# A change to a kernel

A Trainium2 kernel in Tile. Each change is traced through the code before it is run; then its result is given, and at the end why.

## The inputs

From the reference program:

~~~python
D_MODEL = 1024
BATCH = 1
SEQ = 2048
DEPTH = 1
D_MIX = D_MODEL
S5_WIDTH = D_MIX // 4
S5_GROUP = 16
S5_GROUPS = S5_WIDTH // S5_GROUP
S5_STATE = 64
S5_MIN_DECAY = 1e-4
GLA_WIDTH = D_MIX // 2
GLA_HEADS = 4
GLA_DV = GLA_WIDTH // GLA_HEADS
GLA_DK = GLA_DV // 2
GLA_KEY_WIDTH = GLA_HEADS * GLA_DK
GLA_GATE_RANK = 16
GLA_TAU = 16.0
GLA_CHUNK = 64
LRU_WIDTH = D_MIX - S5_WIDTH - GLA_WIDTH
LRU_BLOCKS = 8
LRU_BLOCK = LRU_WIDTH // LRU_BLOCKS
LRU_CONV = 4
LRU_C = 8.0
D_FF = 4 * D_MODEL
DEEPNORM_ALPHA = (2 * DEPTH) ** 0.25
DEEPNORM_BETA = (8 * DEPTH) ** -0.25
LN_EPS = 1e-5
RMS_EPS = 1e-6
SPLIT_SIZES = (S5_WIDTH, GLA_KEY_WIDTH, GLA_KEY_WIDTH, GLA_WIDTH, GLA_WIDTH,
               GLA_GATE_RANK, LRU_WIDTH, LRU_WIDTH)
D_IN = sum(SPLIT_SIZES)
kernel_name = 'hymba_style_s5_gla_rglru_deepnorm'
_first_inputs = setup_inputs
_narrow_inputs = setup_inputs
~~~

The reference program's inputs, by name, type and shape:

~~~text
x: float32 [1, 2048, 1024]
ln_in_g: float32 [1024]
ln_in_b: float32 [1024]
w_in: float32 [1, 1024, 2320]
s5_lambda_re: float32 [1, 16, 64]
s5_lambda_im: float32 [1, 16, 64]
s5_log_dt: float32 [1, 16]
s5_b_re: float32 [1, 16, 64, 16]
s5_b_im: float32 [1, 16, 64, 16]
s5_c_re: float32 [1, 16, 16, 64]
s5_c_im: float32 [1, 16, 16, 64]
s5_d: float32 [1, 256]
s5_w_glu: float32 [1, 256, 256]
gla_w_gate_up: float32 [1, 16, 256]
gla_b_gate: float32 [1, 256]
gla_norm_g: float32 [1, 128]
lru_conv_w: float32 [1, 4, 256]
lru_conv_b: float32 [1, 256]
lru_w_r: float32 [1, 8, 32, 32]
lru_b_r: float32 [1, 256]
lru_w_i: float32 [1, 8, 32, 32]
lru_b_i: float32 [1, 256]
lru_lambda: float32 [1, 256]
w_out: float32 [1, 1024, 1024]
ln1_g: float32 [1, 1024]
ln1_b: float32 [1, 1024]
mlp_w1: float32 [1, 1024, 4096]
mlp_w2: float32 [1, 4096, 1024]
ln2_g: float32 [1, 1024]
ln2_b: float32 [1, 1024]
~~~

## The kernel

This version passes the check below. Parts that the changes do not touch are left out, as marked.

~~~python
import itertools
import math
from contextlib import ExitStack
import concourse.bass as bass
import concourse.tile as tile
from concourse import mybir
from concourse.masks import make_identity
from concourse._compat import with_exitstack
F32 = mybir.dt.float32
F32R = mybir.dt.float32r
I32 = mybir.dt.int32
AF = mybir.ActivationFunctionType
ALU = mybir.AluOpType
P = 128
SEQ = 2048
D = 1024
KD = D // P
DFF = 4096
ALPHA = 2.0 ** 0.25
LN_EPS = 1e-5
RMS_EPS = 1e-6
TAU_INV = 1.0 / 16.0
BLK = 512
NBLK = SEQ // BLK
C_U, C_Q, C_K, C_V, C_R, C_GZ, C_LX, C_LG = 0, 256, 512, 768, 1280, 1792, 1808, 2064
NCH = SEQ // 8
GLA_PERIOD = 8
BUDGET = 2.4
POOL_BUDGET = 2.2
NP = [384, 512, 0, 512, 512, 512]
DEBUG = True
# ... lines 32 to 39 left out
):
    nc = tc.nc
    S, T = nc.scalar, nc.tensor
    PSUM = bass.MemoryType.PSUM
    xf = x[0]
    of = out[0]
# ... lines 46 to 48 left out
        def __init__(self, eng):
            self.eng, self.cost = eng, 0.0
        def __getattr__(self, name):
            fn = getattr(self.eng, name)
            def call(*a, **k):
                n = 1
                for ap in a[:2]:
                    if hasattr(ap, "shape"):
                        n = max(n, math.prod(ap.shape[1:]))
                self.cost += 0.14 + n / 930.0
                return fn(*a, **k)
            return call
    V = Counted(nc.vector)
    G = Counted(nc.gpsimd)
    def load(dst, src):
        nc.sync.dma_start(dst, src)
    store = load
    def stt(E, o_, a, s, b, op0, op1, tmp=None):
        if E is V:
            V.scalar_tensor_tensor(o_, a, s, b, op0=op0, op1=op1)
        else:
            E.tensor_scalar(o_ if tmp is None else tmp, a, s, None, op0=op0)
            E.tensor_tensor(o_, o_ if tmp is None else tmp, b, op=op1)
    const = ctx.enter_context(tc.tile_pool(name="const", bufs=1))
    dram = ctx.enter_context(tc.tile_pool(name="dram", bufs=1, space=bass.MemoryType.DRAM))
    actp = ctx.enter_context(tc.tile_pool(name="actp", bufs=1))
    wp = ctx.enter_context(tc.tile_pool(name="wp", bufs=1))
    rowp = ctx.enter_context(tc.tile_pool(name="rowp", bufs=3))
    WST = 3
    wst = ctx.enter_context(tc.tile_pool(name="wst", bufs=WST))
    smallp = ctx.enter_context(tc.tile_pool(name="smallp", bufs=4))
    psp = ctx.enter_context(tc.tile_pool(name="psp", bufs=1, space=PSUM))
    PS_BUFS = {"mm": 3, "tp": 1, "gla": 3, "s5": 1}
    def psum(tag, shape, nm):
        return psp.tile(shape, F32, tag=tag, name=nm, bufs=PS_BUFS[tag])
    ring = ["mm", "gla", "mm", "gla", "mm", "gla", "s5"]
    ring_at = [0]
    def psum_any(shape, nm):
        ring_at[0] = (ring_at[0] + 1) % len(ring)
        return psum(ring[ring_at[0]], shape, nm)
    h_d = dram.tile([SEQ, D], F32, name="h_d")
    mix_d = dram.tile([KD, P, SEQ], F32, name="mix_d")
    u_d = dram.tile([SEQ, 256], F32, name="u_d")
    y_d = dram.tile([SEQ, 256], F32, name="y_d")
    toep_d = dram.tile([16, 16, P], F32, name="toep_d")
    s5w_d = dram.tile([P, 16, 5, P], F32, name="s5w_d")
    tab_d = dram.tile([64, 16, 2, NCH + 1], F32, name="tab_d")
    act = actp.tile([P, 2, KD, 2, BLK], F32R, name="act")
    def f(ap):
        return ap.bitcast(F32)
    def ln_gb(pool, g_ap, b_ap, nm):
        g_t = pool.tile([P, D], F32, tag="gb", name=f"g_{nm}", bufs=2)
        b_t = pool.tile([P, D], F32, tag="gb", name=f"b_{nm}", bufs=2)
        load(g_t, g_ap.partition_broadcast(P))
        load(b_t, b_ap.partition_broadcast(P))
        return g_t, b_t
    def ln_row(r, gb, nm, npool=0):
        st = smallp.tile([P, 2, 6], F32, tag="lnst", name=f"st_{nm}")
        for c in range(2):
            V.bn_stats(st[:, c, :], r[:, c * 512:(c + 1) * 512])
        mv = smallp.tile([P, 2], F32, tag="lnmv", name=f"mv_{nm}")
        V.bn_aggr(mv, st)
        rs = smallp.tile([P, 3], F32, tag="lnrs", name=f"rs_{nm}")
        V.tensor_scalar(rs[:, 0:1], mv[:, 1:2], LN_EPS, None, op0=ALU.add)
        G.tensor_tensor(rs[:, 1:2], rs[:, 0:1], mhalf_c, op=ALU.pow)
        if npool:
            c = slice(D - npool, D)
            stt(G, rs[:, 2:3], mv[:, 0:1], -1.0, rs[:, 1:2], ALU.mult, ALU.mult)
            S.activation(r[:, c], r[:, c], AF.Identity, scale=rs[:, 1:2], bias=rs[:, 2:3])
            G.tensor_tensor(r[:, c], r[:, c], gb[0][:, c], op=ALU.mult)
            G.tensor_tensor(r[:, c], r[:, c], gb[1][:, c], op=ALU.add)
        if npool < D:
            c = slice(0, D - npool)
            V.scalar_tensor_tensor(r[:, c], r[:, c], mv[:, 0:1], gb[0][:, c], op0=ALU.subtract, op1=ALU.mult)
            V.scalar_tensor_tensor(r[:, c], r[:, c], rs[:, 1:2], gb[1][:, c], op0=ALU.mult, op1=ALU.add)
    def rows_to_act(r, half, t, kh, nm, tag="tp"):
        tp = psum(tag, [P, 4, P], f"tp_{nm}_{kh}")
        for j in range(4):
            k = 4 * kh + j
            T.transpose(tp[:, j, :], r[:, k * P:(k + 1) * P], ident)
        hi = act[:, half, 4 * kh:4 * kh + 4, 0, t * P:(t + 1) * P]
        lo = act[:, half, 4 * kh:4 * kh + 4, 1, t * P:(t + 1) * P]
        S.activation(hi, tp, AF.Copy)
        V.tensor_tensor(lo, tp, f(hi), op=ALU.subtract)
    plan = []
    units = []
    class Unit:
        def __init__(self, shape, srcs, nm, extra):
            self.shape, self.srcs, self.nm, self.extra = shape, srcs, nm, extra
            self.first = len(plan)
            self.last = self.first
            self.st = self.tile = self.slot = None
            units.append(self)
    class Col:
        def __init__(self, nm, view, c0, w, nk, c1=None, w1n=0, extra=False):
            self.a = (nm, view, c0, w, nk, c1, w1n, extra)
            self.u = {}
        def get(self, i):
            nm, view, c0, w, nk, c1, w1n, extra = self.a
            if i not in self.u:
                ks = slice(i * nk, (i + 1) * nk)
                srcs = [((ALL, ALL, slice(0, w)), view[:, ks, c0:c0 + w])]
                if w1n:
                    srcs.append(((ALL, ALL, slice(w, w + w1n)), view[:, ks, c1:c1 + w1n]))
                self.u[i] = Unit([nk, w + w1n], srcs, f"{nm}_{i}", extra)
            return self.u[i]
    ALL = slice(None)
    def tick(us, pe, ev=None, pre=(), post=()):
        for u in us:
            u.last = len(plan)
        plan.append((us, pe, ev, list(pre), list(post)))
    def in_col(c0, w, nm, **kw):
        return Col(nm, w_in_v, c0, w, 512 // w, **kw)
    def mm3(ps, lhs, rhs, first, last):
        T.matmul(ps, lhs[0], rhs[0], start=first, stop=False)
        T.matmul(ps, lhs[0], rhs[1], start=False, stop=False)
        T.matmul(ps, lhs[1], rhs[0], start=False, stop=last)
    def add_T(col, half, nm, ev, bank=lambda nm: psum("mm", [P, BLK], nm), pre=((), ()), post=((), ())):
        box = {}
        def pe(i):
            if i == 0:
                box["ps"] = bank(f"pz_{nm}")
            un = col.get(i).tile
            for kk in range(4):
                k = 4 * i + kk
                mm3(box["ps"], (un[:, 0, kk, :], un[:, 1, kk, :]),
                    (act[:, half, k, 0, :], act[:, half, k, 1, :]), k == 0, k == KD - 1)
        tick([col.get(0)], lambda: pe(0), None, pre[0], post[0])
        tick([col.get(1)], lambda: pe(1), lambda: ev(box["ps"]), pre[1], post[1])
    def add_rows(col, half, t, n, nm, ev, pre=(), post=()):
        box = {}
        us = [col.get(i) for i in range(4)]
        def pe():
            ps = box["ps"] = psum("mm", [P, n], f"pr_{nm}")
            tk = slice(t * P, t * P + P)
            for i in range(4):
                for kk in range(2):
                    k = 2 * i + kk
                    mm3(ps, (act[:, half, k, 0, tk], act[:, half, k, 1, tk]),
                        (us[i].tile[:, 0, kk, :], us[i].tile[:, 1, kk, :]), k == 0, k == KD - 1)
        tick(us, pe, lambda: ev(box["ps"]), pre, post)
    def bind(fn, *a):
        return lambda *b: fn(*a, *b)
    stored = {}
    def mix_store(k, tok, src):
        n = src.shape[1]
        store(mix_d[k][:, tok:tok + n], src)
        stored[k, tok // BLK] = stored.get((k, tok // BLK), 0) + n
    def col2(ap, nm):
        t = const.tile([P, 2], F32, name=nm)
        load(t, ap.rearrange("(c p) -> p c", p=P))
        return t
    MAGIC = 12582912.0
    def exp_acc(dst, src, pool, nm, shape, E):
        a = [pool.tile(list(shape), F32, name=f"ea{i}_{nm}") for i in range(4)]
        ni = pool.tile(list(shape), I32, name=f"eai_{nm}")
# ... lines 205 to 221 left out
    def lru_loads():
# ... lines 223 to 229 left out
        cw = pr["cw"] = const.tile([P, 2, 4], F32, name="lcw")
        for ct in range(2):
            load(cw[:, ct, :], lru_conv_w[0][:, ct * P:(ct + 1) * P].rearrange("j p -> p j"))
        yield
        bd = pr["bd"] = const.tile([P, 2, 2, P], F32, name="lbd")
# ... lines 235 to 241 left out
    def lru_params():
        pr = lru["p"]
        lam = pr["lam"]
        e = const.tile([P, 2], F32, name="lru_e")
        w_ = const.tile([P, 8], F32, name="lru_w")
        V.tensor_scalar(w_[:, 0:2], lam, -1.0, None, op0=ALU.mult)
        V.tensor_tensor(w_[:, 2:4], lam, w_[:, 0:2], op=ALU.min)
        yield from exp_acc(e, w_[:, 2:4], const, "lru", (P, 2), V)
        yield
        V.tensor_scalar(w_[:, 4:6], e, 2.0, None, op0=ALU.add)
# ... lines 252 to 256 left out
        q_ = const.tile([P, 2], F32, name="lru_q")
# ... lines 258 to 262 left out
        c4 = const.tile([P, 2], F32, name="lru_c4")
# ... lines 264 to 267 left out
        c8n = const.tile([P, 2], F32, name="lru_c8n")
        V.tensor_scalar(c8n, c4, -2.0, None, op0=ALU.mult)
        pr["c8n"] = c8n
        carry = const.tile([P, 2], F32, name="lru_carry")
        V.memset(carry, 0.0)
        pr["carry"] = carry
    def gla_loads():
        pr = gla["p"]
        pr["bg"] = col2(gla_b_gate[0], "gbg")
        ng = pr["ng"] = const.tile([P, 1], F32, name="gng")
        load(ng, gla_norm_g[0].rearrange("(p o) -> p o", o=1))
        yield
        wgu = pr["wgu"] = const.tile([16, 256], F32, name="wgu")
        load(wgu, gla_w_gate_up[0])
        yield
    def s5_loads():
        for nm, src in (("lr", s5_lambda_re), ("li", s5_lambda_im)):
            t = s5[nm] = const.tile([P, 16], F32, name=f"s5_{nm}")
            for h in range(2):
                load(t[64 * h:64 * h + 64], src[0].rearrange("g p -> p g"))
            yield
        s5["dtb"] = const.tile([P, 16], F32, name="s5_dtb")
        load(s5["dtb"], s5_log_dt[0].partition_broadcast(P))
        yield
    def gla_params():
        pr = gla["p"] = {}
        cm = const.tile([P, 4, 64], F32, name="cmask")
# ... lines 295 to 297 left out
        mk = const.tile([P, 1, P], I32, name="mk")
        mf = const.tile([P, P], F32, name="mf")
# ... lines 300 to 307 left out
        for nm in ("qz", "kz", "kd", "sc"):
            pr[nm] = const.tile([P, 4, P], F32, name=f"gla_{nm}")
            G.memset(pr[nm], 0.0)
    s5 = {}
    def s5_tables(pool):
        def t16(nm):
            return pool.tile([P, 16], F32, name=f"s5_{nm}")
        def TT(o_, a, b, op):
            G.tensor_tensor(o_, a, b, op=op)
        lr, li, dtb, dt = s5["lr"], s5["li"], s5["dtb"], t16("dt")
        yield from exp_acc(dt, dtb, pool, "dt", (P, 16), G)
        G.tensor_scalar(lr, lr, -1e-4, None, op0=ALU.min)
        lrdt, th, mag = t16("lrdt"), t16("th"), t16("mag")
        TT(lrdt, lr, dt, ALU.mult)
        TT(th, li, dt, ALU.mult)
        yield
        yield from exp_acc(mag, lrdt, pool, "mag", (P, 16), G)
        yield
        n, r, z_, sp, cp = t16("n"), t16("r"), t16("z"), t16("sp"), t16("cp")
# ... lines 327 to 344 left out
        ni = pool.tile([P, 16], I32, name="s5_ni")
        b0 = pool.tile([P, 16], I32, name="s5_b0")
        b1 = pool.tile([P, 16], I32, name="s5_b1")
        sg = t16("sg")
        cs, sn = t16("cs"), t16("sn")
        yield "next"
# ... lines 351 to 356 left out
        V.tensor_scalar(b1, ni, 2, None, op0=ALU.bitwise_and)
        V.tensor_copy(sg, b1)
        V.tensor_scalar(sg, sg, -1.0, 1.0, op0=ALU.mult, op1=ALU.add)
        TT(sn, sn, sg, ALU.mult)
        G.tensor_scalar(n, n, 1.0, None, op0=ALU.add)
        yield "next"
        V.tensor_copy(ni, n)
        V.tensor_scalar(b1, ni, 2, None, op0=ALU.bitwise_and)
        V.tensor_copy(sg, b1)
        V.tensor_scalar(sg, sg, -1.0, 1.0, op0=ALU.mult, op1=ALU.add)
        TT(cs, cs, sg, ALU.mult)
        yield
        apr, api = s5["apr"], s5["api"]
# ... lines 370 to 407 left out
        lb = pool.tile([P, 8, 2, 17], F32, name="s5_lb")
        la = pool.tile([P, 8, 2, 17], F32, name="s5_la")
        wp_ = pool.tile([P, 8, 2, 8], F32, name="s5_wp")
        wq_ = pool.tile([P, 8, 2, 8], F32, name="s5_wq")
        for _ in range(3):
# ... lines 413 to 439 left out
        for g in range(8):
            tb4 = pool.tile([P, 2, NCH + 1], F32, tag="s5_tab", name="s5_tab")
            p_ = pool.tile([P, 16, 16], F32, tag="s5_p", name="s5_p")
            q_ = pool.tile([P, 16, 16], F32, tag="s5_q", name="s5_q")
# ... lines 444 to 465 left out
    def s5_operands(pool):
        def TT(o_, a, b, op):
            V.tensor_tensor(o_, a, b, op=op)
        fr, fi = s5["fr"], s5["fi"]
        b_1, b_2, tb = (pool.tile([P, 16, 16], F32, tag=f"x{i}", name=f"s5_b{i}") for i in range(3))
# ... lines 471 to 478 left out
        ct_ = pool.tile([P, 2, 2, P], F32, tag="x3", name="s5_cst")
# ... lines 480 to 494 left out
        TT(bb2, bb2, tb, ALU.subtract)
        tp = psum("s5", [P, 2, 2, P], "s5_ctp")
        for hf in range(2):
            for i in range(2):
                T.transpose(tp[:, hf, i, :], ct_[:, hf, i, :], ident)
        yield "next"
        for i, o_ in enumerate((s5["c1p"], s5["c2p"])):
            V.tensor_copy(o_.rearrange("p (h g) c -> p h (g c)", h=2), tp[:, :, i, :])
        c1p = s5["c1p"]
        V.tensor_scalar(c1p[64:128], c1p[64:128], -1.0, None, op0=ALU.mult)
        yield
    def s5_chunks(pool):
        def TT(o_, a, b, op):
            V.tensor_tensor(o_, a, b, op=op)
        bb1, bb2, c1p, c2p = s5["bb1"], s5["bb2"], s5["c1p"], s5["c2p"]
        apr, api = s5["apr"], s5["api"]
        dsk = pool.tile([16, 16], F32, name="s5_dsk")
        load(dsk, s5_d[0].rearrange("(g c) -> c g", c=16))
        ar3 = pool.tile([P, 3, P], F32, tag="x3", name="s5_ar3")
# ... lines 514 to 521 left out
        def over_c(t, gs, ds):
            return t[:, gs, ds].unsqueeze(3).to_broadcast(shp)
        def over_d(t, gs):
            return t[:, gs].unsqueeze(2).to_broadcast(shp)
        w5s = [gbin.tile([P, 2, 4, P], F32, tag="gb", name=f"s5_w5{i}", bufs=2) for i in range(2)]
# ... lines 527 to 532 left out
        for bt in range(8):
            gs = slice(2 * bt, 2 * bt + 2)
            w5 = w5s[bt % 2]
            xb, xc, xr = (pool.tile([P, 2, 8, 16], F32, tag=f"x{i}", name=f"s5_x{i}") for i in range(3))
# ... lines 537 to 547 left out
            yield "next"
            tp = psum("s5", [P, 2, 2, P], "s5_xtp")
            for j in range(2):
                T.transpose(tp[:, 0, j, :], xr[:, j].rearrange("p j c -> p (j c)"), ident)
            for j in range(2):
                g = 2 * bt + j
                T.matmul(tp[0:16, 1, j, 0:16], bb1[:, g, :], c1p[:, g, :], start=True, stop=True)
                T.matmul(tp[0:16, 1, j, 16:P], bb1[:, g, :], w5[:, j, 2, 0:P - 16], start=True, stop=True)
            yield "next"
            S.activation(w5[:, :, 0, :], tp[:, 0], AF.Copy)
            S.activation(w5[:, :, 1, 0:64], tp[:, 0, :, 64:128], AF.Copy, scale=-1.0)
            S.activation(w5[:, :, 1, 64:128], tp[:, 0, :, 0:64], AF.Copy)
            tf = pool.tile([16, 2, P], F32, tag="tf", name="s5_tf", bufs=2)
            S.activation(tf, tp[0:16, 1], AF.Copy)
            for j in range(2):
                g = 2 * bt + j
                V.scalar_tensor_tensor(tf[:, j, 0:16], ident[0:16, 0:16], dsk[:, g:g + 1],
                                       tf[:, j, 0:16], op0=ALU.mult, op1=ALU.add)
            late.append(bind(store, toep_d[:, gs], tf))
            late.append(bind(store, s5w_d[:, gs, 0:4], w5))
            yield
        yield "next"
# ... lines 570 to 577 left out
        def __setitem__(self, k, v):
            dict.__setitem__(self, k, v)
            if DEBUG:
                print("z", at["tick"] if k != "x" else 0, k)
    z = Log()
    late = []
    def wait(*keys):
        while not all(k in z for k in keys):
            yield
            yield
    def lru_work():
        pool = lpool
        pr = lru["p"]
        for sb in range(2):
            for ct in range(2):
                for b in (2 * sb, 2 * sb + 1):
                    yield from wait(("lx", b, ct))
                    nm = f"{b}_{ct}"
                    xl = z["lx", b, ct]
                    xc = pool.tile([P, BLK], F32, tag="l_xc", name=f"xc_{nm}")
                    S.activation(xc, xl[:, 3:3 + BLK], AF.Identity, scale=pr["cw"][:, ct, 3:4],
                                 bias=pr["cb"][:, ct:ct + 1])
                    for j in range(3):
                        V.scalar_tensor_tensor(xc, xl[:, j:j + BLK], pr["cw"][:, ct, j:j + 1], xc,
                                               op0=ALU.mult, op1=ALU.add)
                    yield
                    yield
                    yield
                    ps = psum("tp", [P, BLK], f"lps_{nm}_0")
                    T.matmul(ps, pr["bd"][:, ct, 0, :], xc, start=True, stop=True)
                    yield
                    rt = pool.tile([P, BLK], F32, tag="l_r", name=f"lr_{nm}")
                    S.activation(rt, ps, AF.Sigmoid, bias=pr["br"][:, ct:ct + 1])
                    yield
                    ps = psum("tp", [P, BLK], f"lps_{nm}_1")
                    T.matmul(ps, pr["bd"][:, ct, 1, :], xc, start=True, stop=True)
                    yield
                    gi = pool.tile([P, BLK], F32, tag="l_gi", name=f"lgi_{nm}")
                    pt = pool.tile([P, BLK], F32, tag="l_p", name=f"lp_{nm}")
                    S.activation(gi, ps, AF.Sigmoid, bias=pr["bi"][:, ct:ct + 1])
                    S.activation(pt, rt, AF.Tanh, scale=pr["c4"][:, ct:ct + 1])
                    S.activation(rt, rt, AF.Exp, scale=pr["c8n"][:, ct:ct + 1])
                    V.tensor_tensor(xc, xc, gi, op=ALU.mult)
                    yield
                    yield
                    S.activation(gi, pt, AF.Sqrt)
                    V.scalar_tensor_tensor(xc, rt, 1.0, xc, op0=ALU.add, op1=ALU.mult)
                    V.scalar_tensor_tensor(rt, rt, 1.0, pt, op0=ALU.add, op1=ALU.mult)
                    V.tensor_scalar(rt, rt, -1.0, 1.0, op0=ALU.mult, op1=ALU.add)
                    yield
                    yield
                    yield from wait(("lg", b, ct))
                    V.tensor_tensor(xc, xc, gi, op=ALU.mult)
                    V.tensor_tensor_scan(gi, rt, xc, pr["carry"][:, ct:ct + 1], op0=ALU.mult, op1=ALU.add)
                    V.tensor_copy(pr["carry"][:, ct:ct + 1], gi[:, BLK - 1:BLK])
                    V.tensor_tensor(gi, gi, z["lg", b, ct], op=ALU.mult)
                    late.append(bind(mix_store, 6 + ct, b * BLK, gi))
        z["lru"] = True
    gstate = {0: None, 1: None}
    def gla_unit(i, b, hp, s):
# ... lines 638 to 640 left out
        nm = f"{b}_{hp}_{s}"
        q, k, v, gzT = z["q", b, hp], z["k", b, hp], z["v", b, hp], z["gz", b]
        yield
        pg = psum("gla", [P, 256], f"pg_{nm}")
        T.matmul(pg, pr["wgu"][:, hp * P:hp * P + P], gzT[0:16, o:o + 256], start=True, stop=True)
        yield
        a_ = pool.tile([P, 256], F32, tag="g_a", name=f"ga_{nm}")
        b_ = pool.tile([P, 256], F32, tag="g_b", name=f"gb_{nm}")
        c_ = pool.tile([P, 256], F32, tag="g_c", name=f"gc_{nm}")
        d_ = pool.tile([P, 256], F32, tag="g_d", name=f"gd_{nm}")
# ... lines 651 to 666 left out
        dec = smallp.tile([P, 4], F32, tag="g_dec", name=f"dec_{nm}")
# ... lines 668 to 670 left out
        for dst, fac, src in ((qz, c_, q), (kz, d_, k)):
            for h in range(2):
                rows = slice(64 * h, 64 * h + 64)
                V.tensor_tensor(dst[rows, :, 64 * h:64 * h + 64],
                                src[rows, o:o + 256].rearrange("p (c i) -> p c i", i=64),
                                fac[rows].rearrange("p (c i) -> p c i", i=64), op=ALU.mult)
        z["gla_qk", i] = True
        yield
        yield
        yield
        ps = psum("gla", [P, 4, P], f"gps_{nm}")
        for c in range(4):
            T.matmul(ps[:, c, :], kz[:, c, :], qz[:, c, :], start=True, stop=True)
        kt = psum("gla", [P, 2, P], f"kt_{nm}")
        for t in range(2):
            T.transpose(kt[:, t, :], b_[:, t * P:t * P + P], ident)
        yield
        sc = pr["sc"]
        for par in range(2):
            for h in range(2):
                rows, cols = slice(64 * h, 64 * h + 64), slice(64 * par, 64 * par + 64)
                S.activation(kd[rows, :, par, rows], kt[cols, :, rows], AF.Copy)
        V.copy_predicated(sc, pr["mk"].to_broadcast([P, 4, P]), ps)
        yield
        up = psum("gla", [P, 4, P], f"up_{nm}")
        for c in range(4):
            T.matmul(up[:, c, :], pr["kd"][:, c, :], v[:, 4 * s + c, :], start=True, stop=True)
# ... lines 698 to 700 left out
        for c in range(4):
            states.append(st)
            ns = pool.tile([P, P], F32, tag="g_s", name=f"gs_{nm}_{c}", bufs=6)
            if st is None:
# ... lines 705 to 709 left out
        yield
        ov = psum("gla", [P, 4, P], f"ov_{nm}")
        for c in range(4):
            T.matmul(ov[:, c, :], sc[:, c, :], v[:, 4 * s + c, :], start=True, stop=states[c] is None)
# ... lines 714 to 717 left out
        ss = smallp.tile([P, 4], F32, tag="g_ss", name=f"ss_{nm}")
        on = pool.tile([P, 4, P], F32, tag="g_x", name=f"on_{nm}")
# ... lines 720 to 727 left out
        for _ in range(3):
            yield
        ot = psum("gla", [P, 4, P], f"ot_{nm}")
        for c in range(4):
            T.transpose(ot[:, c, :], on[:, c, :], ident)
        yield
        yield from wait(("r", b, hp, 0), ("r", b, hp, 1))
        mo = pool.tile([P, 2, 256], F32, tag="g_x", name=f"mo_{nm}")
        tok = b * BLK + o
        for h in range(2):
            V.scalar_tensor_tensor(mo[:, h, :].rearrange("p (c i) -> p c i", i=64), ot[:, :, 64 * h:64 * h + 64],
                                   pr["ng"], z["r", b, hp, h][:, o:o + 256].rearrange("p (c i) -> p c i", i=64),
                                   op0=ALU.mult, op1=ALU.mult)
            late.append(bind(mix_store, 2 + 2 * hp + h, tok, mo[:, h, :]))
        z["gla", i] = True
    def s5_load_u(sb, bt):
        uk = s5["pool"].tile([P, 8, 32], F32, tag="s_u", name=f"uk_{sb}_{bt}")
        load(uk, u_d[sb * 1024:sb * 1024 + 1024, 32 * bt:32 * bt + 32].rearrange("(k j) c -> k j c", j=8))
        return uk
    def s5_load_w(sb, bt):
        w5 = s5["pool"].tile([P, 2, 5, P], F32, tag="s_w5", name=f"w5_{sb}_{bt}", bufs=2)
        load(w5, s5w_d[:, 2 * bt:2 * bt + 2])
        tb = s5["pool"].tile([P, 2, 2, P + 1], F32, tag="s_tab", name=f"tab_{sb}_{bt}")
        for h in range(2):
            load(tb[64 * h:64 * h + 64], tab_d[:, 2 * bt:2 * bt + 2, :, sb * P:sb * P + P + 1])
        return w5, tb
    def s5_batch(sb, bt, uk, w5, tb):
        pool = s5["pool"]
        nm = f"{sb}_{bt}"
        ug = pool.tile([P, 2, 8, 16], F32, tag="s_ug", name=f"ug_{nm}")
        S.activation(ug.rearrange("k g j c -> k j g c"), uk.rearrange("k j (g c) -> k j g c", c=16), AF.Copy)
        yield
        tp = psum("s5", [P, 2, P], f"utp_{nm}")
        for j in range(2):
            T.transpose(tp[:, j, :], ug[:, j].rearrange("k j c -> k (j c)"), ident)
        yield
        uT = pool.tile([P, 2, P], F32, tag="s_uT", name=f"uT_{nm}", bufs=2)
        S.activation(uT, tp, AF.Copy)
        for _ in range(3):
            yield
        ps = psum("s5", [P, 2, 2, P], f"sw_{nm}")
        for w in range(2):
            for j in range(2):
                T.matmul(ps[:, w, j, :], w5[:, j, w, :], uT[:, j, :], start=True, stop=True)
        yield
        m1 = pool.tile([P, 2, P], F32, tag="s_m1", name=f"m1_{nm}")
        m2 = pool.tile([P, 2, P], F32, tag="s_m2", name=f"m2_{nm}")
        gt = pool.tile([P, 2, P + 1], F32, tag="s_g", name=f"gt_{nm}")
        cr = s5["carry"][:, 2 * bt:2 * bt + 2]
        V.tensor_tensor(m1, ps[:, 0], tb[:, :, 0, 1:P + 1], op=ALU.mult)
        V.tensor_tensor(m2, ps[:, 1], tb[:, :, 1, 1:P + 1], op=ALU.mult)
        V.tensor_copy(gt[:, :, 0], cr)
        V.tensor_tensor(m1, m1, m2, op=ALU.add)
        for j in range(2):
            g = 2 * bt + j
            V.tensor_tensor_scan(gt[:, j, 1:P + 1], s5["rho"][:, g:g + 1].to_broadcast([P, P]), m1[:, j, :],
                                 s5["carry"][:, g:g + 1], op0=ALU.mult, op1=ALU.add)
# ... lines 785 to 787 left out
        for _ in range(3):
            yield
        py = psum("s5", [P, 2, P], f"py_{nm}")
        for j in range(2):
            T.matmul(py[:, j, :], uT[:, j, :], w5[:, j, 4, :], start=True, stop=False)
# ... lines 793 to 795 left out
        yk = pool.tile([P, 8, 2, 16], F32, tag="s_yk", name=f"yk_{nm}")
        S.activation(yk.rearrange("k j g c -> k g j c"), py.rearrange("k g (j c) -> k g j c", c=16),
                     AF.Gelu_apprx_tanh)
        def out_():
            store(y_d[sb * 1024:sb * 1024 + 1024, 32 * bt:32 * bt + 32].rearrange("(k j) c -> k j c", j=8),
                  yk.rearrange("k j g c -> k j (g c)"))
            z["y", sb, bt] = True
        late.append(out_)
    def s5_work():
        todo = [(sb, bt) for sb in range(2) for bt in range(8)]
        running = []
        got = {}
        yield from wait(("u", 0), "s5 ready")
        while todo or running:
            if todo and ("u", todo[0][0]) in z:
# ... lines 811 to 819 left out
                    running.remove(g)
            if "go" in got:
                g = s5_batch(*todo.pop(0), got["u"], *got["w"])
                next(g)
                running.append(g)
                got = {}
            yield
            for g in running:
                next(g)
            yield
        z["s5"] = True
    def glu_load(sb, q):
        yr = s5["pool"].tile([P, 2, 256], F32, tag="s_yr", name=f"yr_{sb}_{q}")
        tok = sb * 1024 + 256 * q
        load(yr, y_d[tok:tok + 256, :].rearrange("(t p) c -> p t c", p=P))
        return yr
    def glu_work():
        yield from wait("s5 ready")
        pool = s5["pool"]
        for sb in range(2):
            yield from wait(*[("y", sb, bt) for bt in range(8)])
            yr = glu_load(sb, 0)
            for _ in range(4):
                yield
            for q in range(4):
                tok = sb * 1024 + 256 * q
                nm = f"{sb}_{q}"
                yield
                tp = psum("tp", [P, 2, 256], f"ytp_{nm}")
                for t in range(2):
                    for hf in range(2):
                        T.transpose(tp[:, hf, t * P:t * P + P], yr[:, t, hf * P:hf * P + P], ident)
                yield
                yT = pool.tile([P, 2, 256], F32, tag="s_yT", name=f"yT_{nm}")
                S.activation(yT, tp, AF.Copy)
                if q < 3:
                    yr = glu_load(sb, q + 1)
                yield
                ps = psum("tp", [P, 2, 256], f"glu_{nm}")
                for ct in range(2):
                    for hf in range(2):
                        T.matmul(ps[:, ct, :], s5["wglu"][:, hf, ct * P:ct * P + P], yT[:, hf, :],
                                 start=(hf == 0), stop=(hf == 1))
                yield
                sg = pool.tile([P, 2, 256], F32, tag="s_sg", name=f"sg_{nm}")
                S.activation(sg, ps, AF.Sigmoid)
                V.tensor_tensor(sg, sg, yT, op=ALU.mult)
                for ct in range(2):
                    late.append(bind(mix_store, ct, tok, sg[:, ct, :]))
                yield
                yield
        z["glu"] = True
    lru_halo = {}
    def ev_lx(b, ct, ps):
        xl = lpool.tile([P, BLK + 3], F32, tag="l_x", name=f"xl_{b}_{ct}")
        if b == 0:
            V.memset(xl[:, 0:3], 0.0)
        else:
            V.tensor_copy(xl[:, 0:3], lru_halo[ct])
        S.activation(xl[:, 3:BLK + 3], ps, AF.Copy)
        ha = smallp.tile([P, 3], F32, tag=f"l_halo{ct}", name=f"halo_{b}_{ct}", bufs=2)
        V.tensor_copy(ha, xl[:, BLK:BLK + 3])
        lru_halo[ct] = ha
        z["lx", b, ct] = xl
    def ev_lg(b, ct, ps):
        lg = lpool.tile([P, BLK], F32, tag="l_g", name=f"lg_{b}_{ct}")
        S.activation(lg, ps, AF.Gelu_apprx_tanh)
        z["lg", b, ct] = lg
    made = {}
    def replaces(tag, bufs, key, b, hp):
        made.setdefault(tag, []).append((b, hp))
        if len(made[tag]) > bufs:
            ob, ohp = made[tag][-1 - bufs]
            drain((key, gla_order.index((ob, ohp, 1))))
    def ev_qk(nm, b, hp, scale, ps):
        replaces(nm, 2, "gla_qk", b, hp)
        t = gpool.tile([P, BLK], F32, tag=f"g_{nm}", name=f"{nm}_{b}_{hp}", bufs=2)
        S.activation(t, ps, AF.Copy, scale=scale)
        z[nm, b, hp] = t
    def ev_r(b, hp, h, ps):
        replaces(f"r{h}", 2, "gla", b, hp)
        t = gpool.tile([P, BLK], F32, tag=f"g_sr{h}", name=f"sr_{b}_{hp}_{h}", bufs=2)
        S.activation(t, ps, AF.Silu)
        z["r", b, hp, h] = t
    vt = {}
    def ev_v(b, hp, t, ps):
        if t == 0:
            replaces("v", 3, "gla_v", b, hp)
            vt[b, hp] = gpool.tile([P, 8, P], F32, tag="g_v", name=f"v_{b}_{hp}", bufs=3)
            if hp == 0:
                vt["gr", b] = gpool.tile([P, 4, 16], F32, tag="g_gr", name=f"gr_{b}")
# ... lines 911 to 916 left out
        if t == 3:
            z["v", b, hp] = vt[b, hp]
            if hp == 0:
                active.append(gz_work(b))
    def gz_work(b):
        yield
        gzp = psum("gla", [16, BLK], f"gzp_{b}")
        for t in range(4):
            T.transpose(gzp[:, t * P:t * P + P], vt["gr", b][:, t, :], ident)
        yield
        gzT = gpool.tile([16, BLK], F32, tag="g_gz", name=f"gzT_{b}", bufs=2)
        S.activation(gzT, gzp, AF.Copy)
        z["gz", b] = gzT
    def ev_u(b, t, ps):
        ur = smallp.tile([P, 256], F32, tag="u_row", name=f"ur_{b}_{t}", bufs=2)
        S.activation(ur, ps, AF.Copy)
        tok = b * BLK + t * P
        def out_():
            store(u_d[tok:tok + P, :], ur)
            if t == 3 and b % 2 == 1:
                z["u", b // 2] = True
        late.append(out_)
    rows = {}
    def x_load(b, t, pool=None, tag="row"):
        r = (pool or rowp).tile([P, D], F32, tag=tag, name=f"xr_{b}_{t}")
        load(r, xf[b * BLK + t * P:b * BLK + t * P + P, :])
        rows[b, t] = r
    def x_norm(b, t, npool=0):
        ln_row(rows[b, t], z["gb_in"], f"in{b}_{t}", npool)
        late.append(lambda: store(h_d[b * BLK + t * P:b * BLK + t * P + P, :], rows[b, t]))
    def h_load(b, t):
        r = rowp.tile([P, D], F32, tag="row", name=f"hr_{b}_{t}")
        load(r, h_d[b * BLK + t * P:b * BLK + t * P + P, :])
        rows[b, t] = r
    def tr(b, t, kh, tag="tp"):
        return lambda: rows_to_act(rows[b, t], b % 2, t, kh, f"h{b}_{t}", tag)
    def mix_load(b, k):
        assert stored.get((k, b)) == BLK and stored.get((k + 1, b)) == BLK, (b, k)
        st = rowp.tile([P, 2, BLK], F32, tag="row", name=f"mx_{b}_{k}")
        load(st, mix_d[k:k + 2, :, b * BLK:(b + 1) * BLK].rearrange("k p t -> p k t"))
        rows["mix", b, k] = st
    def mix_split(b, k):
        st = rows["mix", b, k]
        S.activation(act[:, b % 2, k:k + 2, 0, :], st, AF.Copy)
        V.tensor_tensor(act[:, b % 2, k:k + 2, 1, :], st, f(act[:, b % 2, k:k + 2, 0, :]), op=ALU.subtract)
    def u_tick(col, b, t, **kw):
        add_rows(col, b % 2, t, 256, f"u_{b}_{t}", bind(ev_u, b, t), **kw)
    def v_tick(col, b, hp, t, **kw):
        add_rows(col, b % 2, t, 272 if hp == 0 else 256, f"v{hp}_{b}_{t}", bind(ev_v, b, hp, t), **kw)
    def T_ticks(key, col, b, **kw):
        kind = key[0]
        if kind in ("q", "k"):
            ev = bind(ev_qk, kind, b, key[1], 0.125 if kind == "q" else 1.0)
        elif kind == "r":
            ev = bind(ev_r, b, key[1], key[2])
        elif kind == "lx":
            ev = bind(ev_lx, b, key[1])
        else:
            ev = bind(ev_lg, b, key[1])
        add_T(col, b % 2, "_".join(str(i) for i in key) + f"_{b}", ev, **kw)
    def T_col(key, sb):
        kind = key[0]
        c0 = {"q": C_Q, "k": C_K, "r": C_R, "lx": C_LX, "lg": C_LG}[kind]
        c0 += P * (2 * key[1] + key[2] if kind == "r" else key[1])
        return in_col(c0, P, "_".join(str(i) for i in key) + f"_{sb}")
    def both(key, sb):
        col = T_col(key, sb)
        for b in (2 * sb, 2 * sb + 1):
            T_ticks(key, col, b)
    def lru_cols(sb, ct):
        cx, cg = T_col(("lx", ct), sb), T_col(("lg", ct), sb)
        for b in (2 * sb, 2 * sb + 1):
            T_ticks(("lx", ct), cx, b)
            T_ticks(("lg", ct), cg, b)
    hooks = {}
    for sb in range(2):
# ... lines 993 to 995 left out
        if sb == 0:
            def trs(i):
                return [tr(i // 4, i % 4, 0), tr(i // 4, i % 4, 1, "s5")]
            for t in range(4):
                first = [bind(x_norm, 0, 0, NP[0]), lambda: stage_weights(0, 0)] + trs(0) if t == 0 else []
                u_tick(cu, 0, t, pre=first + [bind(x_norm, (t + 1) // 4, (t + 1) % 4, NP[(t + 1) // 4])],
                       post=trs(t + 1))
                v_tick(cv, 0, 0, t)
            cq = T_col(("q", 0), sb)
            T_ticks(("q", 0), cq, 0)
            for t in range(4):
                u_tick(cu, 1, t, pre=[bind(x_norm, 1, t + 1, NP[1])] if t < 3 else [], post=trs(t + 5) if t < 3 else [])
                v_tick(cv, 1, 0, t)
            hooks["startup"] = len(plan)
# ... lines 1010 to 1038 left out
        for i, (k_, c) in enumerate(zip(keys, cols)):
            pre, post = [[], []], [[], []]
            if sb == 0:
                for j in range(2):
                    t = 2 * i + j
                    if t < 4:
                        pre[j].append(tr(2, t, 0))
                        post[j].append(tr(2, t, 1))
            else:
                for j in range(2):
                    t = 2 * i + j
                    if t < 4:
                        pre[j].append(bind(mix_split, 0, 2 * t))
            T_ticks(k_, c, b1, pre=pre, post=post)
        hooks["end", sb] = len(plan)
    def hook(n, fn, *a):
        plan[n][3].append(bind(fn, *a))
    for t, (nl, pool, tag) in enumerate(((1, 1, "r1"), (2, 0, "row"), (4, 0, "row"), (6, 0, "row"))):
        hook(nl, lambda t=t, pool=pool, tag=tag: x_load(1, t, z["rowx"] if pool else None, tag))
# ... lines 1058 to 1062 left out
    def acc_load(b, t):
        r = z["accp"].tile([P, D], F32, tag="acc", name=f"acc_{b}_{t}")
        load(r, h_d[b * BLK + t * P:b * BLK + t * P + P, :])
        accs[b, t] = r
    def add_out_proj(b):
        half = b % 2
        box = {}
        def bank(t, nm):
            if b < 2:
                return psum("mm" if t < 3 else "s5", [P, 512], nm)
            return psum_any([P, 512], nm)
        for dh in range(2):
            ds_ = slice(dh * 512, dh * 512 + 512)
            for k in range(KD):
                un = Unit([512], [((ALL,), w_out[0][k * P:(k + 1) * P, ds_])], f"wo_{b}_{dh}_{k}", False)
                def pe(dh=dh, k=k, un=un):
                    for t in range(4):
                        if k == 0:
                            box[t] = bank(t, f"po_{b}_{dh}_{t}")
                        tk = slice(t * P, t * P + P)
                        mm3(box[t], (act[:, half, k, 0, tk], act[:, half, k, 1, tk]),
                            (un.tile[:, 0], un.tile[:, 1]), k == 0, k == KD - 1)
                def ev(ds_=ds_):
                    for t in range(4):
                        r = accs[b, t]
                        V.scalar_tensor_tensor(r[:, ds_], r[:, ds_], ALPHA, box[t], op0=ALU.mult, op1=ALU.add)
                tick([un], pe, ev if k == KD - 1 else None)
    def ln1(b, t, npool=0):
        ln_row(accs[b, t], z["gb1"], f"ln1_{b}_{t}", npool)
    def h1t(b, t, kh, tag="tp"):
        rows_to_act(accs[b, t], b % 2, t, kh, f"h1T{b}_{t}", tag)
    def set_gb(key, g_ap, b_ap, nm):
        z[key] = ln_gb(z["gbp"], g_ap, b_ap, nm)
    FB = 256
    NFB = DFF // FB
    def add_mlp(sb):
        hid = {}
        cols = {}
        def p1(fb, fi, th, **kw):
# ... lines 1102 to 1104 left out
            def ev(ps):
                hd = z["hidp"].tile([P, 2, BLK], F32R, tag="hid", name=f"hid_{nm}", bufs=6)
                rl = z["hidp"].tile([P, BLK], F32, tag="rl", name=f"rl_{nm}", bufs=2)
                S.activation(rl, ps, AF.Relu)
                S.activation(hd[:, 0], rl, AF.Square)
                V.tensor_tensor(rl, rl, rl, op=ALU.mult)
                V.tensor_tensor(hd[:, 1], rl, f(hd[:, 0]), op=ALU.subtract)
                hid[fb, th, fi] = hd
            add_T(cols[fb, fi], th, f"ph_{nm}", ev, bank=lambda nm_: psum_any([P, BLK], nm_), **kw)
        def p2(fb):
# ... lines 1115 to 1120 left out
            for t in range(8):
# ... lines 1122 to 1124 left out
                def pe(t=t, th=th, tk=tk, box=box):
                    for dh in range(2):
                        ps = box[dh] = psum_any([P, 512], f"pf_{sb}_{fb}_{t}_{dh}")
                        for fi in range(2):
                            hd = hid[fb, th, fi]
                            un = us[fi, dh].tile
                            mm3(ps, (hd[:, 0, tk], hd[:, 1, tk]), (un[:, 0], un[:, 1]), fi == 0, fi == 1)
                def ev(t=t, th=th, tt=tt, box=box):
                    acc = accs[2 * sb + th, tt]
                    for dh in range(2):
                        ds_ = slice(dh * 512, dh * 512 + 512)
                        if fb == 0:
                            V.scalar_tensor_tensor(acc[:, ds_], acc[:, ds_], ALPHA, box[dh], op0=ALU.mult, op1=ALU.add)
                        else:
                            V.tensor_tensor(acc[:, ds_], acc[:, ds_], box[dh], op=ALU.add)
                    if fb == NFB - 1:
                        ln_row(acc, z["gb2"], f"ln2_{sb}_{t}", LN2_POOL[sb][t] * NP[3])
                        tok = sb * 1024 + t * P
                        late.append(lambda: store(of[tok:tok + P, :], acc))
                tick([us[fi, dh] for dh in range(2) for fi in range(2)], pe, ev)
        for a in ((0, 0, 0), (0, 1, 0), (1, 0, 0), (0, 0, 1), (0, 1, 1)):
# ... lines 1146 to 1157 left out
    for sb in range(2):
# ... lines 1159 to 1166 left out
        for t in range(4):
# ... lines 1168 to 1170 left out
            hook(o0 + 18 + t, acc_load, b1, t)
            hook(o0 + 16 + 2 * t, ln1, b0, t, NP[4])
            for kh in range(2):
                hook(o0 + 20 + 2 * t + kh, h1t, b0, t, kh)
            hook(m0, ln1, b1, t, NP[5])
            for kh in range(2):
                hook(m0 + 1 + t, h1t, b1, t, kh, ("tp", "gla")[kh])
        hook(o0 + 1, set_gb, "gb1", ln1_g[0], ln1_b[0], f"ln1{sb}")
        hook(m0 + 24, set_gb, "gb2", ln2_g[0], ln2_b[0], f"ln2{sb}")
# ... lines 1180 to 1183 left out
    cst = const.tile([P, 8], F32, name="cst")
    ident = const.tile([P, P], F32, name="ident")
# ... lines 1186 to 1188 left out
    for nm, shp in (("rho", [P, 16]), ("carry", [P, 16]), ("apr", [P, 16, 9]), ("api", [P, 16, 9]),
                    ("fr", [P, 16]), ("fi", [P, 16])):
        s5[nm] = const.tile(shp, F32, name=f"s5{nm}")
    slots = []
    for i in range(6):
        slots.append((wp, f"w{i}"))
    free = list(slots)
    NSTART = hooks["startup"]
    opened = {}
    def open_pool(nm, bufs=1, **kw):
        cm = tc.tile_pool(name=nm, bufs=bufs, **kw)
        opened[nm] = cm
        return cm.__enter__()
    def close_pool(nm):
        opened.pop(nm).__exit__(None, None, None)
    active = []
    gen2 = []
    at = {"tick": -1, "dma": 0, "split": 0, "gla": 0, "gla_at": -99, "gla_n": 0}
    gla_order = [(2 * sb + i, hp, s) for sb in range(2) for hp in range(2) for i in range(2) for s in range(2)]
    def stage_weights(n, upto):
        while at["split"] < len(units):
# ... lines 1210 to 1223 left out
            u.tile = pool.tile([P, 2] + u.shape, F32R, tag=tag, name=f"w_{u.nm}", bufs=1)
# ... lines 1225 to 1228 left out
    def pump_dma():
        while at["dma"] < min(len(units), max(at["split"], 4) + WST):
            u = units[at["dma"]]
            u.st = wst.tile([P] + u.shape, F32, tag="wst", name=f"st_{u.nm}")
            for ix, src in u.srcs:
                load(u.st[ix], src)
            at["dma"] += 1
    def step():
        for g in list(active):
            if next(g, g) is g:
                if active.index(g) < at["gla_n"]:
                    at["gla_n"] -= 1
                active.remove(g)
    def drain(*keys):
        while not all(k_ in z for k_ in keys):
            if DEBUG:
                print("drain", keys, at["tick"], at["gla"])
            step()
            step()
            for e in late:
                e()
            late.clear()
    def filler_work():
        pool = open_pool("s5a")
        for nm in ("bb1", "bb2", "c1p", "c2p"):
            s5[nm] = pool.tile([P, 16, 16], F32, name=f"s5{nm}")
        x_load(2, 0)
        yield "next"
        yield from lru_params()
        opn = s5_operands(pool)
        for t in range(8):
            b = 2 + t // 4
            if t < 7:
                x_load(2 + (t + 1) // 4, (t + 1) % 4)
            x_norm(b, t % 4, NP[2])
            yield next(opn, None)
        z["f ln"] = 1
        yield from opn
        z["f opn"] = 1
        while "s5 tables" not in z:
            yield "next"
        close_pool("s5tab")
        yield from s5_chunks(pool)
        close_pool("s5a")
        close_pool("gbin")
        s5["pool"] = open_pool("s5p")
        s5["wglu"] = s5["pool"].tile([P, 2, 256], F32, name="wglu")
        load(s5["wglu"], s5_w_glu[0].rearrange("(h p) c -> p h c", p=P))
        yield "next"
        z["s5 ready"] = True
    with tc.manual_schedule():
        gpool = open_pool("glap", side="right")
        gbin = open_pool("gbin")
        z["wpx"] = open_pool("wpx")
        z["rowx"] = open_pool("rowx")
        x_load(0, 0)
        z["gb_in"] = ln_gb(gbin, ln_in_g, ln_in_b, "in")
        make_identity(nc, ident)
        stu = z["rowx"].tile([P, KD, 256], F32, tag="su", name="st_u")
        for hf in range(2):
# ... lines 1289 to 1300 left out
        for n, (us, pe, ev, pre, post) in enumerate(plan):
# ... lines 1302 to 1306 left out
            if n == NSTART:
# ... lines 1308 to 1312 left out
                filler = filler_work()
                gen2.append(s5_tables(open_pool("s5tab", side="right")))
                active.append(lru_work())
                active.append(s5_work())
                active.append(glu_work())
            if n == hooks["op", 0]:
                drain("lru", "s5", "glu")
# ... lines 1320 to 1334 left out
            for e in pre:
                e()
            lates, late[:] = late[:], []
            step()
            stage_weights(n, n)
# ... lines 1340 to 1360 left out
            if ev is not None:
                pend.append(ev)
            for u in us:
                if u.last == n and u.slot is not None:
                    free.append(u.slot)
        assert not pend or True
        for e in pend:
            e()
        for e in late:
            e()
    for nm in list(opened)[::-1]:
        close_pool(nm)
_INS = ['x', 'ln_in_g', 'ln_in_b', 'w_in', 's5_lambda_re', 's5_lambda_im', 's5_log_dt',
# ... lines 1374 to 1377 left out
_OUTS = [((1, 2048, 1024), 'float32')]
def kernel(**inputs):
    import numpy as _np
    import concourse.bacc as _bacc
    import concourse.tile as _tile
    from concourse import mybir as _mybir
    from concourse.bass_utils import run_bass_kernel_spmd as _run
    nc = _bacc.Bacc("TRN2", target_bir_lowering=False, num_devices=1)
    arrays, args = {}, []
    for name in _INS:
        a = _np.ascontiguousarray(inputs[name])
        arrays[f"in_{name}_dram"] = a
        args.append(nc.dram_tensor(f"in_{name}_dram", a.shape, _mybir.dt.from_np(a.dtype), kind="ExternalInput").ap())
    for i, (shape, dtype) in enumerate(_OUTS):
        dt = _mybir.dt.from_np(_np.dtype(dtype))
        args.append(nc.dram_tensor(f"out_{i}_dram", shape, dt, kind="ExternalOutput").ap())
# ... lines 1394 to 1399 left out
~~~

## The check

Each version is built for the chip and then run in the instruction-level simulator with its race detector on. The run must end, and the outputs must be finite and agree with the reference within bounds. A version can fail by a data race, a semaphore race, a deadlock, NaN or inf, wrong values, a read of memory that it has not written, or a refusal by the build. The simulator fills memory that was never written with NaN and refuses most reads of bytes that still belong to an earlier tile. Tile gives a tile its slot at its first write; tiles of one tag take their slots in the order in which the code first writes them, while other ready work may be reordered; a deadlock over slots is found when the kernel is built. The race detector takes semaphore waits and drains, with what follows from them, as order. Queue order serves between TensorE's matmuls and transposes, except in the row-tile case below; on another engine it does not order a compute instruction's write after an earlier compute instruction's read, whatever the distance. It also counts as data races, when nothing orders them, two engines on one PSUM bank and 32-partition quadrant, reads included; two matmuls from different row tiles of one tiling mode into one bank and quadrant; and two Pool instructions in which different Q7 cores both read or both write the same 16 partitions, the cores being counted from each operand's start partition. A wait on an engine's compute instruction covers its earlier compute instructions. Most reads of SBUF or PSUM bytes last written under another tensor's name are refused, padding included.

## Change 1, to the kernel above

~~~diff
--- before.py
+++ after.py
@@ -102,12 +102,16 @@
         load(g_t, g_ap.partition_broadcast(P))
         load(b_t, b_ap.partition_broadcast(P))
         return g_t, b_t
-    def ln_row(r, gb, nm, npool=0):
+    def ln_row(*a):
+        for _ in ln_steps(*a):
+            pass
+    def ln_steps(r, gb, nm, npool=0):
         st = smallp.tile([P, 2, 6], F32, tag="lnst", name=f"st_{nm}")
         for c in range(2):
             V.bn_stats(st[:, c, :], r[:, c * 512:(c + 1) * 512])
         mv = smallp.tile([P, 2], F32, tag="lnmv", name=f"mv_{nm}")
         V.bn_aggr(mv, st)
+        yield
         rs = smallp.tile([P, 3], F32, tag="lnrs", name=f"rs_{nm}")
         V.tensor_scalar(rs[:, 0:1], mv[:, 1:2], LN_EPS, None, op0=ALU.add)
         G.tensor_tensor(rs[:, 1:2], rs[:, 0:1], mhalf_c, op=ALU.pow)
@@ -120,6 +124,7 @@
         if npool < D:
             c = slice(0, D - npool)
             V.scalar_tensor_tensor(r[:, c], r[:, c], mv[:, 0:1], gb[0][:, c], op0=ALU.subtract, op1=ALU.mult)
+            yield
             V.scalar_tensor_tensor(r[:, c], r[:, c], rs[:, 1:2], gb[1][:, c], op0=ALU.mult, op1=ALU.add)
     def rows_to_act(r, half, t, kh, nm, tag="tp"):
         tp = psum(tag, [P, 4, P], f"tp_{nm}_{kh}")
@@ -600,9 +605,8 @@
                     for j in range(3):
                         V.scalar_tensor_tensor(xc, xl[:, j:j + BLK], pr["cw"][:, ct, j:j + 1], xc,
                                                op0=ALU.mult, op1=ALU.add)
-                    yield
-                    yield
-                    yield
+                    for _ in range(3):
+                        yield
                     ps = psum("tp", [P, BLK], f"lps_{nm}_0")
                     T.matmul(ps, pr["bd"][:, ct, 0, :], xc, start=True, stop=True)
                     yield
@@ -756,7 +760,8 @@
         nm = f"{sb}_{bt}"
         ug = pool.tile([P, 2, 8, 16], F32, tag="s_ug", name=f"ug_{nm}")
         S.activation(ug.rearrange("k g j c -> k j g c"), uk.rearrange("k j (g c) -> k j g c", c=16), AF.Copy)
-        yield
+        for _ in range(3):
+            yield
         tp = psum("s5", [P, 2, P], f"utp_{nm}")
         for j in range(2):
             T.transpose(tp[:, j, :], ug[:, j].rearrange("k j c -> k (j c)"), ident)
@@ -842,32 +847,29 @@
             for _ in range(4):
                 yield
             for q in range(4):
-                tok = sb * 1024 + 256 * q
-                nm = f"{sb}_{q}"
                 yield
-                tp = psum("tp", [P, 2, 256], f"ytp_{nm}")
+                tp = psum("tp", [P, 2, 256], f"ytp_{sb}_{q}")
                 for t in range(2):
                     for hf in range(2):
                         T.transpose(tp[:, hf, t * P:t * P + P], yr[:, t, hf * P:hf * P + P], ident)
                 yield
-                yT = pool.tile([P, 2, 256], F32, tag="s_yT", name=f"yT_{nm}")
+                yT = pool.tile([P, 2, 256], F32, tag="s_yT", name=f"yT_{sb}_{q}")
                 S.activation(yT, tp, AF.Copy)
                 if q < 3:
                     yr = glu_load(sb, q + 1)
-                yield
-                ps = psum("tp", [P, 2, 256], f"glu_{nm}")
+                for _ in range(3):
+                    yield
+                ps = psum("tp", [P, 2, 256], f"glu_{sb}_{q}")
                 for ct in range(2):
                     for hf in range(2):
                         T.matmul(ps[:, ct, :], s5["wglu"][:, hf, ct * P:ct * P + P], yT[:, hf, :],
                                  start=(hf == 0), stop=(hf == 1))
                 yield
-                sg = pool.tile([P, 2, 256], F32, tag="s_sg", name=f"sg_{nm}")
+                sg = pool.tile([P, 2, 256], F32, tag="s_sg", name=f"sg_{sb}_{q}")
                 S.activation(sg, ps, AF.Sigmoid)
                 V.tensor_tensor(sg, sg, yT, op=ALU.mult)
                 for ct in range(2):
-                    late.append(bind(mix_store, ct, tok, sg[:, ct, :]))
-                yield
-                yield
+                    late.append(bind(mix_store, ct, sb * 1024 + 256 * q, sg[:, ct, :]))
         z["glu"] = True
     lru_halo = {}
     def ev_lx(b, ct, ps):
@@ -941,8 +943,11 @@
         r = (pool or rowp).tile([P, D], F32, tag=tag, name=f"xr_{b}_{t}")
         load(r, xf[b * BLK + t * P:b * BLK + t * P + P, :])
         rows[b, t] = r
-    def x_norm(b, t, npool=0):
-        ln_row(rows[b, t], z["gb_in"], f"in{b}_{t}", npool)
+    def x_norm(*a):
+        for _ in x_steps(*a):
+            pass
+    def x_steps(b, t, npool=0):
+        yield from ln_steps(rows[b, t], z["gb_in"], f"in{b}_{t}", npool)
         late.append(lambda: store(h_d[b * BLK + t * P:b * BLK + t * P + P, :], rows[b, t]))
     def h_load(b, t):
         r = rowp.tile([P, D], F32, tag="row", name=f"hr_{b}_{t}")
@@ -1260,7 +1265,7 @@
             b = 2 + t // 4
             if t < 7:
                 x_load(2 + (t + 1) // 4, (t + 1) % 4)
-            x_norm(b, t % 4, NP[2])
+            yield from x_steps(b, t % 4, NP[2])
             yield next(opn, None)
         z["f ln"] = 1
         yield from opn
~~~

### Trace

1. The hunks in order.
 - `ln_row` becomes a wrapper that exhausts the new generator `ln_steps`. It has one yield after `V.bn_aggr(mv, st)` and one between the two wide `scalar_tensor_tensor` calls. Tags lnst, lnmv, lnrs in smallp (4 bufs); row tiles.
 - `lru_work`: three yields become `for _ in range(3): yield`.
 - `s5_batch`: one yield after `ug` becomes three. Tags s_ug, s_w5, s_tab, s_uT; PSUM tag s5.
 - `glu_work`: inlined names, three yields between `yT` and the second PSUM tile, two trailing yields gone. PSUM tag tp; s_yr, s_yT, s_sg.
 - `x_norm` becomes a wrapper over `x_steps`.
 - `filler_work` does `yield from x_steps(...)`.

2. Does exhausting the wrapper trace what the old body traced? `for _ in ln_steps(*a): pass` runs the body to its end with no other code between. Callers pass positionally: `ln_row(accs[b, t], z["gb1"], f"ln1_{b}_{t}", npool)`, `ln_row(acc, z["gb2"], ..., LN2_POOL[sb][t] * NP[3])`, and `bind(x_norm, 0, 0, NP[0])`, where `bind` is `lambda *b: fn(*a, *b)`. No printed caller uses a keyword, so hooks and evictions emit the same instructions as before.

3. The filler: `NP[2]` is 0, so `if npool:` is skipped, and each of the eight norms yields twice, 16 extra plain yields. Is None a legal value there? `yield next(opn, None)` and the plain yields of `lru_params` already hand None out, so the driver in the left-out main loop handles it.

4. Can a smallp tile be lost while a norm is suspended? `mv` is written before the first yield and read after it, before the second. Other allocations of lnmv would come from `x_norm` in the `pre` lists of the startup ticks or from `ln1`. The startup ones have `n < NSTART`, and the filler is created at `n == NSTART`; `ln1` hooks sit at `o0 + 16` and later. Even an intruder or two would fit four buffers. `rs[:, 1:2]` is written by Pool before the second yield and read by VectorE after it, a dependency Tile tracks through the tile.

5. Row slots: rowp holds three. Trip t=0: row (2,0) loaded earlier, x_load(2,1), norm of (2,0), its store appended to `late`. Trip 1 loads (2,2). Trip 2 loads (2,3), which needs the slot of (2,0), so the store of (2,0) must be flushed by then. One norm costs about 2×0.69 + 0.15 + 0.14 + 2×1.24, near 4.2 in `Counted` units. A budget of 2.4 therefore splits norms across ticks rather than packing two or three into one. `lates, late[:] = late[:], []` runs each tick. Trip 7 loads nothing (`t < 7`). The distance of two norms between append and slot reuse stays.

6. Does the slower filler let `h_load(2, t)` read `h_d` before its store? The `h_load` hooks are left out, but the `tr(2, t, 0)` calls sit in the last keys of `sb == 0`. After the startup there are twelve T columns with four ticks each, less the q pair already used, plus the hp=1 values: roughly 55 ticks. Eight norms at about two ticks each need about sixteen. The `x_steps` store is appended after `yield from ln_steps`, so it never precedes the norm. The margin looks ample, though the exact hook lines are unseen.

7. `lru_work`: three yields before, three after. Identical.

8. `s5_batch` under `s5_work`. The line `for g in running: next(g)` has no default, so a batch that ended there would raise StopIteration inside a generator. Call 1 is `next(g)` at "go", call 2 follows the first yield, call 3 is in the left-out removal loop, and so on alternately. The end must fall on an odd call, so the yield count must be even. Printed yields before: 1+1+3+1+3 = 9, plus whatever the left-out lines 785-787 and 793-795 hold. Adding two keeps the parity whatever the hidden count is, so the passing version's parity carries over.

9. PSUM tag s5 (one buffer): `utp`, `sw` and `py` all shift by two calls together. Two overlapping batches differ by a start offset, and the offsets between their three tiles are unchanged. `uT` (two buffers) shifts the same way. `ug` is written at call 1 and now read at call 4 instead of call 2. A next batch writing `ug` at its own call 1 must come at least two loop trips later. A slot wait there would put ScalarE behind TensorE transposes of the older batch, traced soon after.

10. Loads are not shifted with the batch: `tb` has one buffer and `w5` two, and both are written by `s5_load_w` from `s5_work`. The last printed reads of `tb` are the two multiplies after `sw`; `w5[:, j, 4, :]` is read at `py`. With one unseen yield assumed, `py` moves from call 10 to call 12, and the multiplies from 7 to 9, one loop trip later. Could a load for the next batch be traced before those reads, holding the sync queue behind them? The gate that fills `got["w"]` and `got["go"]` is in left-out lines 811-819. If it follows progress of `running`, it moves with the batch; if it counts trips, a load may be traced one trip early. Even then the load would wait for VectorE reads that need only operands already loaded, and trouble needs a DMA queued behind it, such as a weight load, to be required first; `pump_dma` keeps at least `WST` = 3 units ahead of the split point. This remains open, with no printed line that makes a cycle.

11. `glu_work`. Per q before: 1+1+1+1+2 = 6 yields; after: 1+1+3+1 = 6. The PSUM tile `glu` moves from call 4 to call 6 of the trip, the same parity, so its place among the two `step()` halves stays. `glu_load(sb, q + 1)` to its transposes: before 1+1+2+1 = 5 yields, after 3+1+1 = 5. `s_yr`: the new load follows the transposes of the old one by a yield. `s_sg` is rewritten six yields later, after `late` has been flushed.

12. The names: `tok` and `nm` are gone; does a use remain? `mix_store` takes `sb * 1024 + 256 * q`, evaluated when `bind` is called, and every name is built from `sb` and `q`. Values at q=0, sb=0: 0; at q=3, sb=1: 1792. The same as before.

13. Without the trailing yields `z["glu"] = True` comes in the same step as the last `late.append`. Does `drain("lru", "s5", "glu")` return with a store pending? Inside `drain` the `late` list is flushed after both steps of the trip, before the keys are tested again. Where it was set in an ordinary tick, the main loop's own flush handles it, and glu would have to end exactly in the tick before `hooks["op", 0]`. `mix_load` asserts `stored` equal to BLK, so a store flushed too late for it would stop the build there, but total glu steps are unchanged.

14. Timing downstream: each s5 batch finishes one loop trip later, so `("y", 0, 7)` and the sb=0 glu stores come about a tick later, ahead of the `mix_load` hooks of block 0. Those hooks are unseen; `drain` covers blocks 2 and 3.

15. Weighing. Arithmetic, operands and tile shapes are unchanged; only trace positions move, and Tile tracks the dependencies. Parities in steps 8 and 11 hold by design. The riskiest access is the `s_tab`/`s_w5` reload of step 10, where a slot deadlock would show at build; the closest printed line is `for g in running: next(g)`, whose paired advance the two added yields respect. The forecast is a pass, with a deadlock as the runner-up.

Verdict before the run: it passes the check (chance of passing: 77 in 100).

### Result

The version passed the check.

## Why change 1 passed

A near version deadlocked:

~~~text
DeadlockException: Deadlock detected!
Tile lg_1_0_2070 (needed by I-2071, InstActivation from kernel.py::888) is waiting for a slot of tag 'l_g' of pool 'lrup' (bufs=1); all of that tag's slots are held by lg_0_0_1858.
If the tiles on a line above must be live at the same time, raise bufs= for their tag or give some of them another tag.
  line 1399, in kernel: with _tile.TileContext(nc) as tc:
~~~

From that version to this one:

~~~diff
--- before.py
+++ after.py
@@ -606,5 +606,5 @@
                         V.scalar_tensor_tensor(xc, xl[:, j:j + BLK], pr["cw"][:, ct, j:j + 1], xc,
                                                op0=ALU.mult, op1=ALU.add)
-                    for _ in range(5):
+                    for _ in range(3):
                         yield
                     ps = psum("tp", [P, BLK], f"lps_{nm}_0")
~~~

The place that the near version shows to be close to breaking is the distance in `lru_work` between taking `xl = z["lx", b, ct]` and the last read of the gate tile, `V.tensor_tensor(gi, gi, z["lg", b, ct], op=ALU.mult)`. Tag `l_g` has one slot (`bufs=1` in the message), and `lru_cols` queues `("lg", ct)` for the second block four ticks after the first. So the read of `lg_0_0` has to be traced soon enough before `ev_lg` writes `lg_1_0`.

Here `for _ in range(3):` restates the three yields it replaced. The body keeps 3+1+1+1+2+2 = 10 yields, besides any in the waits, as in the passing kernel. The near version's `range(5)` made 12. Its message says that the activation writing `lg_1_0` found the only `l_g` slot held by `lg_0_0`.

Likely that activation stood ahead of ScalarE work on which the freeing VectorE read, or VectorE work ahead of it, depends. The message does not name that pair, and the number of `step()` calls per tick is partly left out. That a tile takes its slot at its first write comes from the check's statement, and that `l_g` has one slot from the message; Tile releases that slot only after every access to the old tile.

On a chip. No chip run of this version is shown, and a pass in the simulator leaves that open.

The trace in hindsight. Step 5 miscounts: only one norm, that of (2, 1), lies between the append of the store of (2, 0) and `x_load` of (2, 3), not two; that the distance is unchanged holds. Step 4's list of other lnmv writers leaves out the `ln_row` call with `gb2` in `add_mlp`, which also comes after the filler's norms. Step 14's "about a tick" leaves out the two calls by which the `glu_work` hunk itself delays each store. None of these changes the verdict. Step 7 decided it, with "Identical": the `lru_work` count is 10 yields before and after. It closed the real risk without naming it: no step mentions tag `l_g`, its single slot, or the four ticks from `lg_0_0` to `lg_1_0`. Step 15 ranked the `s_tab`/`s_w5` reload as riskiest instead. The pass settles, for this version, that reload (step 10), the `h_d` order (step 6) and the `mix_load` timing (steps 13 and 14). Steps 6, 9, 10 and 14 rested partly on left-out lines, notably the gate in `s5_work` and the main loop's steps. The recounts of steps 8 and 11 stand: 9 printed yields in `s5_batch`, 6 per trip in `glu_work`, both before and after for the latter.

To carry over. When yields in a traced generator change, count them from the first tile taken to the last read of each tile in a one-slot tag, and compare with the ticks until the next tile of that tag is written.
